# A change to a kernel

A Trainium2 kernel in raw Bass for eight cores. Each change is traced through the code before it is run; then its result is given, and at the end why.

## The inputs

From the reference program:

~~~python
D_MODEL = 1024
BATCH = 8
SEQ = 2048
DEPTH = 2
DEC_BATCH = 128
DEC_SEQ = 4
N_META = 16
D_MIX = D_MODEL
D_MLSTM = D_MIX // 2
D_LRU = D_MIX - D_MLSTM
MLSTM_HEADS = 4
MLSTM_HEAD_DIM = D_MLSTM // MLSTM_HEADS
LRU_BLOCKS = 8
LRU_BLOCK_DIM = D_LRU // LRU_BLOCKS
CONV_WIDTH = 4
LRU_C = 8.0
CHUNK = 64
D_FF = ((8 * D_MODEL // 3 + 127) // 128) * 128
EPS = 1e-6
SPLITS = [D_MLSTM, 2 * D_MLSTM, 3 * D_MLSTM, 4 * D_MLSTM, 4 * D_MLSTM + MLSTM_HEADS,
          4 * D_MLSTM + 2 * MLSTM_HEADS, 4 * D_MLSTM + 2 * MLSTM_HEADS + D_LRU]
D_IN = 4 * D_MLSTM + 2 * MLSTM_HEADS + 2 * D_LRU
def setup_inputs(seed: int = 0) -> dict:
    key = jax.random.key(seed)
    ks = jax.random.split(key, 40)
    f32 = jnp.float32
    def nrm(k, shape, scale):
        return jax.random.normal(k, shape, f32) * scale
    H, dh = MLSTM_HEADS, MLSTM_HEAD_DIM
    a_c = jax.random.uniform(ks[0], (DEPTH, D_LRU), f32, minval=0.9, maxval=0.999)
    s = a_c ** (1.0 / LRU_C)
    lru_lambda = jnp.log(s) - jnp.log1p(-s)
    b_gates = jnp.concatenate([nrm(ks[1], (DEPTH, H), 0.1),
                               3.0 + 3.0 * jax.random.uniform(ks[2], (DEPTH, H), f32)], axis=-1)
    return {
        'x_prompt': nrm(ks[3], (BATCH, SEQ, D_MODEL), 1.0),
        'x_sample': nrm(ks[4], (DEC_BATCH, DEC_SEQ, D_MODEL), 1.0),
        'state_mlstm_C': nrm(ks[5], (DEPTH, DEC_BATCH, H, dh, dh), 0.1),
        'state_mlstm_n': nrm(ks[6], (DEPTH, DEC_BATCH, H, dh), 0.5),
        'state_mlstm_m': nrm(ks[7], (DEPTH, DEC_BATCH, H), 1.0),
        'state_lru_h': nrm(ks[8], (DEPTH, DEC_BATCH, D_LRU), 0.5),
        'state_conv': nrm(ks[9], (DEPTH, DEC_BATCH, CONV_WIDTH - 1, D_LRU), 1.0),
        'meta_tokens': nrm(ks[10], (N_META, D_MODEL), 1.0),
        'g_ff1': 1.0 + nrm(ks[11], (DEPTH, D_MODEL), 0.02),
        'w_ff1_gate': nrm(ks[12], (DEPTH, D_MODEL, D_FF), D_MODEL ** -0.5),
        'w_ff1_up': nrm(ks[13], (DEPTH, D_MODEL, D_FF), D_MODEL ** -0.5),
        'w_ff1_down': nrm(ks[14], (DEPTH, D_FF, D_MODEL), D_FF ** -0.5),
        'g_mix': 1.0 + nrm(ks[15], (DEPTH, D_MODEL), 0.02),
        'w_in': nrm(ks[16], (DEPTH, D_MODEL, D_IN), D_MODEL ** -0.5),
        'b_gates': b_gates,
        'conv_w': nrm(ks[17], (DEPTH, CONV_WIDTH, D_LRU), CONV_WIDTH ** -0.5),
        'conv_b': nrm(ks[18], (DEPTH, D_LRU), 0.02),
        'w_rg_a': nrm(ks[19], (DEPTH, LRU_BLOCKS, LRU_BLOCK_DIM, LRU_BLOCK_DIM), LRU_BLOCK_DIM ** -0.5),
        'b_rg_a': nrm(ks[20], (DEPTH, D_LRU), 0.02),
        'w_rg_x': nrm(ks[21], (DEPTH, LRU_BLOCKS, LRU_BLOCK_DIM, LRU_BLOCK_DIM), LRU_BLOCK_DIM ** -0.5),
        'b_rg_x': nrm(ks[22], (DEPTH, D_LRU), 0.02),
        'lru_lambda': lru_lambda,
        'g_mlstm_out': 1.0 + nrm(ks[23], (DEPTH, D_MLSTM), 0.02),
        'g_lru_out': 1.0 + nrm(ks[24], (DEPTH, D_LRU), 0.02),
        'w_out': nrm(ks[25], (DEPTH, D_MIX, D_MODEL), D_MIX ** -0.5),
        'g_ff2': 1.0 + nrm(ks[26], (DEPTH, D_MODEL), 0.02),
        'w_ff2_gate': nrm(ks[27], (DEPTH, D_MODEL, D_FF), D_MODEL ** -0.5),
        'w_ff2_up': nrm(ks[28], (DEPTH, D_MODEL, D_FF), D_MODEL ** -0.5),
        'w_ff2_down': nrm(ks[29], (DEPTH, D_FF, D_MODEL), D_FF ** -0.5),
        'g_final': 1.0 + nrm(ks[30], (D_MODEL,), 0.02),
    }
~~~

## The kernel

This version passes the check below. Parts that the changes do not touch are left out, as marked.

~~~python
import math
import numpy as np
import concourse.bass as bass
import concourse.mybir as mybir
from concourse.bass_utils import run_bass_kernel_spmd
F32 = mybir.dt.float32
BF16 = mybir.dt.bfloat16
AF = mybir.ActivationFunctionType
ALU = mybir.AluOpType
AX = mybir.AxisListType.X
NCORES = 8
D = 1024
NKC = 8
SEQ = 2048
NMETA = 16
TP = NMETA + SEQ
# ... lines 17 to 19 left out
T = TP + NS
# ... lines 21 to 26 left out
DEPTH = 2
EPS = 1e-6
TILES = [(0, 512), (512, 512), (1024, 512), (1536, 512), (2048, 80)]
NTL = len(TILES)
CHUNKS = [(128 * c, 128) for c in range(16)] + [(2048, 16), (TP, NS)]
NCH = len(CHUNKS)
# ... lines 33 to 35 left out
NR8 = 5
# ... lines 37 to 56 left out
        self.done = sem
# ... lines 58 to 60 left out
    def tick(self, *label):
        self.n += 1
        if label:
            self.labels[label] = self.n
        return 1
    def note(self, *label):
        self.labels[label] = self.n
    def at(self, *label):
        return self.labels.get(label, 0)
    def wait_ge(self, sem, value):
        if value > self.passed.get(id(sem), 0):
            self.passed[id(sem)] = value
            self.e.wait_ge(sem, value)
class Slot:
    def __init__(self, sem):
        self.done = sem
        self.n = 0
    def tick(self):
        self.n += 1
        return 16
# ... lines 81 to 84 left out
def _emit(labels):
# ... lines 86 to 131 left out
    top = [nc.sbuf_base + (-nc.sbuf_base) % 64]
    def SB(nm, shp, dt=F32):
        n = 1
        for s in shp[1:]:
            n *= s
        n *= 2 if dt == BF16 else 4
        t = nc.alloc_sbuf_tensor_at(nm, list(shp), dt, offset=top[0])
        top[0] += n + (-n) % 32
        return t
    ps = [nc.alloc_psum_tensor(f"ps{i}", [128, 512], F32)[:] for i in range(4)]
    num = nc.alloc_psum_tensor("ps45", [128, 2, 512], F32)
    upd = nc.alloc_psum_tensor("ps67", [128, 2, 512], F32)
    ps += [num[:, 0, :], num[:, 1, :], upd[:, 0, :], upd[:, 1, :]]
    num4 = num[:, :, 0:258].rearrange("p g (h e) -> p g h e", e=129)
    upd4 = upd[:, :, 0:258].rearrange("p g (h e) -> p g h e", e=129)
    x = SB("x", [128, NKC, T])
    xn = SB("xn", [128, NKC, T], BF16)
# ... lines 149 to 155 stand in the diff
    tiny = SB("tiny", [128, 1])
    ones_f4 = SB("ones_f4", [H, 128])
    wg = SB("wg", [128, NKC, 36], BF16)
    rs = [SB("rs0", [128, 512]), SB("rs1", [128, 512])]
    wrg = SB("wrg", [128, 2, 4, 128], BF16)
    lruc = SB("lruc", [128, DEPTH, 16])
    stage0 = top[0]
# ... lines 163 to 168 left out
    top[0] = SBUF_END - 1024 - 1056 - 256
# ... lines 170 to 174 left out
    top[0] = stage0
    mixin = SB("m_mixin", [128, H, T], BF16)
    stage1 = top[0]
    top[0] = stage1
# ... lines 179 to 209 left out
    assert top[0] <= keep
    top[0] = qk_at[0]
    qd = [SB(f"s_qd{i}", [128, 16 * 65], BF16) for i in range(3)]
    qn = SB("s_qn", [128, H, 64], BF16)
    assert top[0] <= qk_at[1] - 2 * H * 80 * 2
    top[0] = rows_at
    qd.append(SB("s_qd3", [128, 16 * 65], BF16))
# ... lines 217 to 229 stand in the diff
    car = SB("l_car", [128, 4, 3])
    hcar = SB("l_hcar", [128, 4])
    php = SB("l_php", [128, 4])
    assert top[0] <= keep
# ... lines 234 to 240 left out
    def V(nm, l, j=0, n=1, rows=128):
        o = VOFF[(nm, l)] + j
        return vec[0:rows, o:o + n]
# ... lines 244 to 247 left out
    def w_lr(l, i):
        return l * 32 + 17 + i
    def w_s(l, i):
        return l * 32 + 15 + i
# ... lines 252 to 277 left out
    def lru_over(q, l):
        q.wait_ge(act.done, act.at("rsl", l, NTL - 1))
        q.wait_ge(dve.done, dve.at("yl", l, NTL - 1, 3))
# ... lines 281 to 300 left out
        c0, n = CHUNKS[c]
# ... lines 302 to 310 left out
    def turn(l, *use):
        if use not in turns[l]:
            turns[l].append(use)
        return ps[turns[l].index(use) % 8]
    def bank_freed(l, *use):
# ... lines 316 to 319 left out
        if kind == "px":
            return act.done, act.at("xes" if t == NTL - 1 else "xet", l, *turns[l][k][1:])
        if kind == "out":
            return dve.done, dve.at("xo", l, *turns[l][k][1:])
        if kind == "nmm":
# ... lines 325 to 337 stand in the diff
            pe.wait_ge(dve.done, dve.at("F+", key[0] - 1, 2 * NPC - 1))
        for kc in range(NKC):
            i = pe.e.matmul(pt[:, 0:n], lhsT=ones_b, rhs=xn[:, kc, c0:c0 + n], start=(kc == 0), stop=(kc == NKC - 1))
        i.then_inc(pe.done, pe.tick("nmm", key, ti))
    def before(l, f):
        return (l, 0) if f == 1 else (l - 1, 1)
# ... lines 344 to 350 stand in the diff
        return first + sum(20 * len(p) + 8 * NTL for p in GROUPS[:g])
    def ffn_freed(l, f, k):
# ... lines 353 to 361 left out
            return dve.done, dve.at("x+", l, f, g, k - 2 * U)
        if k % 2 == 1:
# ... lines 364 to 370 stand in the diff
            pe.wait_ge(dve.done, dve.at("xo", l, NTL - 1, NKC - 1))
        for g, pairs in enumerate(GROUPS):
# ... lines 373 to 375 left out
            for ti, (c0, n) in enumerate(TILES):
                for jl in range(nj):
                    jp, jj = pairs[jl // 2], jl % 2
# ... lines 379 to 383 left out
                    if g == 0 and jl == 0:
                        pe.wait_ge(dve.done, dve.at("xn", (l, f), ti))
# ... lines 386 to 423 left out
    def pe_gate_rows(l, t):
        c0, n = TILES[t]
# ... lines 426 to 428 left out
        pe.wait_ge(dve.done, dve.at("xn", (l, "mix"), t))
        for kc in range(NKC):
# ... lines 431 to 450 left out
        c0, n = TILES[t]
# ... lines 452 to 465 left out
        c0, n, t, lo, s = chunk(c)
# ... lines 467 to 475 left out
        c0, n, t, lo, s = chunk(c)
# ... lines 477 to 488 left out
        c0, n, t, lo, s = chunk(c)
# ... lines 490 to 495 left out
        c0, n, t, lo, s = chunk(c)
# ... lines 497 to 520 left out
        c0, n, t, lo, s = chunk(c)
# ... lines 522 to 531 left out
        c0, n, t, lo, s = chunk(c)
# ... lines 533 to 586 left out
    def pe_lru_in(l, t, cc):
        c0, n = TILES[t]
        wt = R8[w_lr(l, cc // 2) % NR8]
        o_ = (cc % 2) * 256
        px, py = turn(l, "px", t, cc), turn(l, "gelu", t, cc)
        pe.wait_ge(*r8_has(w_lr(l, cc // 2)))
        pe.wait_ge(*bank_freed(l, "px", t, cc))
        for kc in range(NKC):
            k = pe.e.matmul(px[:, 0:n], lhsT=wt[:, kc, o_:o_ + 128], rhs=xn[:, kc, c0:c0 + n], start=(kc == 0),
# ... lines 596 to 598 left out
        for kc in range(NKC):
            k = pe.e.matmul(py[:, 0:n], lhsT=wt[:, kc, o_ + 128:o_ + 256], rhs=xn[:, kc, c0:c0 + n], start=(kc == 0),
                            stop=(kc == NKC - 1))
        k.then_inc(pe.done, pe.tick("py", l, t, cc))
# ... lines 603 to 616 stand in the diff
        ph = turn(l, "rln", t)
        pe.wait_ge(*bank_freed(l, "rln", t))
        for cc in range(4):
            pe.wait_ge(act.done, act.at("sqh", l, t, cc))
            k = pe.e.matmul(ph[:, 0:n], lhsT=ones_b, rhs=xn[:, 4 + cc, c0:c0 + n], start=(cc == 0), stop=(cc == 3))
        k.then_inc(pe.done, pe.tick("hss", l, t))
    def pe_out(l, t, m):
        c0, n = TILES[t]
        wt = R8[w_out(l, m // 4) % NR8]
        pt = turn(l, "out", t, m)
        pe.wait_ge(*r8_has(w_out(l, m // 4)))
        pe.wait_ge(*bank_freed(l, "out", t, m))
        pe.wait_ge(dve.done, dve.at("yl", l, t, 3))
        for kc in range(NKC):
            k = pe.e.matmul(pt[:, 0:n], lhsT=wt[:, kc, (m % 4) * 128:(m % 4 + 1) * 128],
                            rhs=mixin[:, kc, c0:c0 + n] if kc < 4 else xn[:, kc - 4, c0:c0 + n], start=(kc == 0),
                            stop=(kc == NKC - 1))
        k.then_inc(pe.done, pe.tick("out", l, t, m))
        if t == NTL - 1 and m % 4 == 3:
# ... lines 636 to 659 stand in the diff
            pe_ffn(l, 0)
            pe_heads(l)
            pe_lru(l)
            pe_ffn(l, 1)
    def norm_before(key):
        l, f = key
        return (l, 0) if f == "mix" else ((l, "mix") if f == 1 else (l - 1, 1))
    def act_square(key, ti):
        c0, n = TILES[ti]
        if key[1] == 1:
            act.wait_ge(dve.done, dve.at("xo", key[0], ti, NKC - 1))
        elif key == (0, 0):
            act.wait_ge(d_x[ti].done, 16)
        else:
            l, f = (key[0], 0) if key[1] == "mix" else (key[0] - 1, 1)
            act.wait_ge(dve.done, dve.at("x+", l, f, LASTG, ti * NKC + NKC - 1))
        act.e.activation(out=xn[:, :, c0:c0 + n], in_=x[:, :, c0:c0 + n], func=AF.Square).then_inc(
            act.done, act.tick("sq", key, ti))
    def act_root(key, ti):
        c0, n = TILES[ti]
        b = ti % 2
        act.wait_ge(pe.done, pe.at("nmm", key, ti))
        if ti >= 2:
            act.wait_ge(dve.done, dve.at("xn", key, ti - 2))
        elif key != (0, 0):
            act.wait_ge(dve.done, dve.at("xn", norm_before(key), NTL - 1 - b))
        act.e.activation(out=rs[b][:, 0:n], in_=norm_bank(key, ti)[:, 0:n], func=AF.Ln, scale=1.0 / D,
                         bias=epsc[:, 0:1]).then_inc(act.done, act.tick("nln", key, ti))
        act.wait_ge(act.done, act.n)
# ... lines 689 to 695 stand in the diff
            nj = 2 * len(pairs)
            b0 = ffn_base(l, f, g)
            for ti, (c0, n) in enumerate(TILES):
                for jl in range(nj):
                    u = ti * nj + jl
                    if g == 0 and leads(l, f) and ti + 1 < NTL and jl == 0:
                        act_square((l, f), ti + 1)
# ... lines 703 to 711 left out
                    act.e.activation(out=sg[u % 2][:, 0:n], in_=ps[(b0 + 2 * u) % 7][:, 0:n], func=AF.Silu).then_inc(
# ... lines 713 to 715 left out
        for ti in range(NTL):
# ... lines 717 to 762 left out
    def act_q(l, t, h):
        n = TILES[t][1]
        act.wait_ge(pe.done, pe.at("pq", l, t, h))
        if t >= 2:
            act.wait_ge(pe.done, pe.at("num", l, 4 * t - 5))
# ... lines 768 to 800 left out
    def act_num_squares(l, c):
        n = chunk(c)[1]
        act.wait_ge(pe.done, pe.at("num", l, c))
# ... lines 804 to 808 left out
        c0, n, t, lo, s = chunk(c)
# ... lines 810 to 813 left out
    def act_heads(l):
        states_over(act, l)
        act.wait_ge(pe.done, pe.at("gmm", l, 0))
        act.e.mul(out=nbf[:], in_=V("b_f", l, rows=H), mul=-1.0).then_inc(act.done, act.tick())
# ... lines 818 to 851 left out
    def act_lru_copy(l, t, cc):
        c0, n = TILES[t]
        npr = min(n, TP - c0)
        px = turn(l, "px", t, cc)
        act.wait_ge(pe.done, pe.at("px", l, t, cc))
        if t > 0 or cc >= 2:
            back = (t, cc - 2) if cc >= 2 else (t - 1, cc + 2)
            act.wait_ge(dve.done, dve.at("xc", l, *back))
            act.wait_ge(pool.done, pool.at("car", l, *back))
        act.e.activation(out=xet[cc % 2][:, 3:3 + npr], in_=px[:, 0:npr], func=AF.Copy).then_inc(
            act.done, act.tick("xet", l, t, cc))
        if t == NTL - 1:
            act.e.activation(out=xes[:, cc, 3:7, :], in_=px[:, npr:n].rearrange("p (t b) -> p t b", b=NSQ),
                             func=AF.Copy).then_inc(act.done, act.tick("xes", l, t, cc))
    def act_lru_gelu(l, t, cc):
        n = TILES[t][1]
        py = turn(l, "gelu", t, cc)
        act.wait_ge(pe.done, pe.at("py", l, t, cc))
        if t > 0:
            act.wait_ge(dve.done, dve.at("hgl", l, t - 1, cc))
        act.e.activation(out=glb[:, cc, 0:n], in_=py[:, 0:n], func=AF.Gelu_apprx_tanh).then_inc(
            act.done, act.tick("gelu", l, t, cc))
    def act_lru_gates(l, t, cc):
        n = TILES[t][1]
# ... lines 876 to 882 stand in the diff
        act.e.activation(out=gi[:, cc, 0:n], in_=pi_[:, 0:n], func=AF.Tanh, bias=lruc[:, l, 12 + cc:13 + cc],
                         scale=0.5).then_inc(act.done, act.tick("ti", l, t, cc))
    def act_lru_decay(l, t, cc):
# ... lines 886 to 892 stand in the diff
        act.e.activation(out=gr[:, cc, 0:n], in_=gr[:, cc, 0:n], func=AF.Exp, bias=lruc[:, l, cc:cc + 1],
                         scale=lruc[:, l, cc:cc + 1]).then_inc(act.done, act.tick("a", l, t, cc))
        act.wait_ge(act.done, act.at("a2", l, t, cc))
        act.e.activation(out=w[:, 0:n], in_=w[:, 0:n], func=AF.Ln, scale=-1.0, bias=1.0).then_inc(
            act.done, act.tick("1-a2", l, t, cc))
        act.wait_ge(act.done, act.at("1-a2", l, t, cc))
        act.e.activation(out=w[:, 0:n], in_=w[:, 0:n], func=AF.Exp, scale=0.5, bias=lnh[:, 0:1]).then_inc(
            act.done, act.tick("root", l, t, cc))
    def act_lru_square(l, t, cc):
        c0, n = TILES[t]
        act.wait_ge(dve.done, dve.at("h", l, t, cc))
        act.wait_ge(pe.done, pe.at("py", l, t, 3))
        act.e.activation(out=xn[:, 4 + cc, c0:c0 + n], in_=gi[:, cc, 0:n], func=AF.Square).then_inc(
            act.done, act.tick("sqh", l, t, cc))
    def act_lru_root(l, t):
        n = TILES[t][1]
        act.wait_ge(pe.done, pe.at("hss", l, t))
        if t > 0:
            act.wait_ge(dve.done, dve.at("yl", l, t - 1, 3))
        act.e.activation(out=rsl[:, 0:n], in_=turn(l, "rln", t)[:, 0:n], func=AF.Ln, scale=1.0 / DLRU,
                         bias=epsc[:, 0:1]).then_inc(act.done, act.tick("rln", l, t))
        act.wait_ge(act.done, act.at("rln", l, t))
        act.e.activation(out=rsl[:, 0:n], in_=rsl[:, 0:n], func=AF.Exp, scale=-0.5).then_inc(
# ... lines 916 to 953 stand in the diff
        for l in range(DEPTH):
            sc = lruc[:, l, 4:8]
            act.e.activation(out=sc, in_=V("lru_lambda", l, 0, 4), func=AF.Exp, scale=-1.0).then_inc(act.done, act.tick())
# ... lines 957 to 962 left out
            act.e.mul(out=lruc[:, l, 8:12], in_=V("b_rg_a", l, 0, 4), mul=0.5).then_inc(act.done, act.tick())
            act.e.mul(out=lruc[:, l, 12:16], in_=V("b_rg_x", l, 0, 4), mul=0.5).then_inc(act.done, act.tick())
# ... lines 965 to 970 left out
    def dve_norm(key, ti, kc):
        c0, n = TILES[ti]
        l, f = key
        g = V("g_final", 0, kc) if f == "end" else V("g_mix" if f == "mix" else ("g_ff1" if f == 0 else "g_ff2"), l, kc)
        dve.wait_ge(act.done, act.at("rs", key, ti))
        dve.e.scalar_tensor_tensor(out=(x if f == "end" else xn)[:, kc, c0:c0 + n], in0=x[:, kc, c0:c0 + n], scalar=g,
# ... lines 977 to 983 stand in the diff
            nj = 2 * len(pairs)
            U = nj * NTL
            b0 = ffn_base(l, f, g)
            for ti, (c0, n) in enumerate(TILES):
                for jl in range(nj):
                    u = ti * nj + jl
# ... lines 990 to 995 left out
                    elif (l, f) != (0, 0):
                        dve.wait_ge(pe.done, pe.at("down", *before(l, f), LASTG, ti * NKC + NKC - 1))
                    dve.e.tensor_tensor(out=hg[:, jl, c0:c0 + n], in0=sg[u % 2][:, 0:n],
                                        in1=ps[(b0 + 2 * u + 1) % 7][:, 0:n], op=ALU.mult).then_inc(
                        dve.done, dve.tick("hg", l, f, g, u))
                    if f == 1 and g == 1 and u == 0:
# ... lines 1002 to 1009 stand in the diff
                    d = ti * NKC + m
                    dve.wait_ge(pe.done, pe.at("down", l, f, g, d))
                    if g > 0:
                        dve.wait_ge(dve.done, dve.at("x+", l, f, g - 1, d))
                    dve.e.scalar_tensor_tensor(out=x[:, m, c0:c0 + n], in0=ps[(b0 + 2 * U + d) % 7][:, 0:n], scalar=0.5,
                                               in1=x[:, m, c0:c0 + n], op0=ALU.mult, op1=ALU.add).then_inc(
# ... lines 1016 to 1019 left out
        for ti in (3, 4) if f == 1 else ():
            for kc in range(NKC):
                dve_norm(key_after(l, f), ti, kc)
    def dve_gate_sums(l, t):
        v = dve.e
        c0, n = TILES[t]
        npr = min(n, TP - c0)
# ... lines 1027 to 1031 left out
        v.tensor_tensor_scan(out=R3[:, 0:npr], data0=R2[0:H, 0:npr], data1=R2[0:H, 0:npr],
                             initial=0.0 if t == 0 else fcar[:, 0:1], op0=ALU.add, op1=ALU.max).then_inc(
            dve.done, dve.tick())
        if t == NTL - 1:
            v.tensor_copy(out=R3[:, npr:npr + NSQ], in_=R2[0:H, npr:npr + NSQ]).then_inc(dve.done, dve.tick())
            for st in range(1, NST):
                s0 = npr + NSQ * st
                dve.wait_ge(dve.done, dve.n)
                v.tensor_tensor(out=R3[:, s0:s0 + NSQ], in0=R3[:, s0 - NSQ:s0], in1=R2[0:H, s0:s0 + NSQ],
                                op=ALU.add).then_inc(dve.done, dve.tick())
        dve.wait_ge(dve.done, dve.n)
        v.tensor_copy(out=fcar[:], in_=R3[:, npr - 1:npr]).then_inc(dve.done, dve.tick())
        v.tensor_tensor(out=R1[:, 0:n], in0=R1[:, 0:n], in1=R3[:, 0:n], op=ALU.add).then_inc(dve.done, dve.tick())
# ... lines 1045 to 1047 left out
    def dve_gate_rows(l, t):
        v = dve.e
        c0, n = TILES[t]
        npr = min(n, TP - c0)
# ... lines 1052 to 1058 left out
        if t == NTL - 1:
            sv = lambda Rt: Rt[:, npr:n].rearrange("p (t b) -> p t b", b=NSQ)
            dve.wait_ge(d_m0.done, 16 * (l + 1))
            v.tensor_tensor(out=mnx[:], in0=R1[:, npr:npr + NSQ], in1=m0[:], op=ALU.max).then_inc(dve.done, dve.tick())
# ... lines 1063 to 1082 left out
    def dve_gate_decays(l, t):
# ... lines 1084 to 1087 left out
        dve.e.tensor_tensor(out=dce[:, :, 0:nd], in0=dcr[:, 0:nd].unsqueeze(1).to_broadcast([H, H, nd]),
                            in1=ident_f[0:H, 0:H].unsqueeze(2).to_broadcast([H, H, nd]), op=ALU.mult).then_inc(
# ... lines 1090 to 1098 left out
        c0, n, t, lo, s = chunk(c)
# ... lines 1100 to 1108 left out
        c0, n, t, lo, s = chunk(c)
# ... lines 1110 to 1127 left out
        c0, n, t, lo, s = chunk(c)
# ... lines 1129 to 1156 left out
    def dve_sample_q(l):
        v = dve.e
        c0, n, t, lo, s = chunk(NCH - 1)
# ... lines 1160 to 1166 left out
        for h in range(H):
            dve.wait_ge(act.done, act.at("q", l, t, h))
            qh = qT(t, h, lo, n)
            v.tensor_tensor(out=qd[h][:].rearrange("p (b u) -> p b u", u=65)[:, :, 0:64:16],
                            in0=qh.rearrange("p (t b) -> p b t", b=NSQ),
                            in1=dcs[:, h, :].unsqueeze(2).to_broadcast([128, NSQ, NST]), op=ALU.mult).then_inc(
                dve.done, dve.tick())
        dve.wait_ge(dve.done, dve.at("nT*", l))
        for h in range(H):
            v.tensor_tensor(out=qn[:, h, :].rearrange("p (t b) -> p t b", b=NSQ),
                            in0=qT(t, h, lo, n).rearrange("p (t b) -> p t b", b=NSQ),
                            in1=nT[:, h, :].unsqueeze(1).to_broadcast([128, NST, NSQ]), op=ALU.mult).then_inc(
                dve.done, dve.tick("qn", l))
    def dve_state_v(l, p):
# ... lines 1181 to 1183 left out
        dve.e.tensor_tensor(out=vwe[:], in0=vwx[0:NS, h, 0:128].unsqueeze(1).to_broadcast([NS, 8, 128]),
                            in1=ind_f[:, 8 * hf:8 * hf + 8].unsqueeze(2).to_broadcast([NS, 8, 128]),
                            op=ALU.mult).then_inc(dve.done, dve.tick("vwe", l, p))
    def dve_state(l, k):
# ... lines 1188 to 1192 left out
        v.tensor_tensor(out=F4, in0=F4, in1=dck[:, h, b0:b0 + 4].unsqueeze(2).to_broadcast([128, 4, 128]),
                        op=ALU.mult).then_inc(dve.done, dve.tick("F*", l, k))
        dve.wait_ge(dve.done, dve.at("F*", l, k))
        dve.wait_ge(pe.done, pe.at("uF", l, k))
        v.tensor_tensor(out=F4, in0=F4, in1=ps[7].rearrange("p (b e) -> p b e", e=128), op=ALU.add).then_inc(
# ... lines 1198 to 1200 left out
    def dve_heads(l):
# ... lines 1202 to 1207 left out
        for kc in range(NKC):
# ... lines 1209 to 1213 left out
        for kc in range(NKC):
# ... lines 1215 to 1238 left out
        v.tensor_tensor(out=nTo[:], in0=nT[:], in1=ps[3][:, 0:H * NSQ].rearrange("p (h b) -> p h b", b=NSQ),
                        op=ALU.add).then_inc(dve.done, dve.tick("nT", l))
        dve_columns(l, NCH - 1)
        dve_hmt(l, NCH - 1)
        stage_end(dve, l, "heads")
        dve.wait_ge(dve.done, dve.n)
    def dve_conv(l, t, cc):
# ... lines 1246 to 1259 stand in the diff
            dve.wait_ge(dve.done, dve.n)
            v.scalar_tensor_tensor(out=xo[:, 0:npr], in0=xe[:, 3 - k:3 - k + npr], scalar=cw(3 - k), in1=xo[:, 0:npr],
                                   op0=ALU.mult, op1=ALU.add).then_inc(dve.done, dve.tick("xc", l, t, cc))
        if t == NTL - 1:
            xcs = xo[:, npr:n].rearrange("p (t b) -> p t b", b=NSQ)
            dve.wait_ge(act.done, act.at("xes", l, t, cc))
            v.tensor_scalar(out=xcs, in0=xes[:, cc, 3:7, :], scalar1=cw(3), scalar2=V("conv_b", l, cc),
                            op0=ALU.mult, op1=ALU.add).then_inc(dve.done, dve.tick())
            for k in range(1, 4):
                dve.wait_ge(dve.done, dve.n)
                v.scalar_tensor_tensor(out=xcs, in0=xes[:, cc, 3 - k:7 - k, :], scalar=cw(3 - k), in1=xcs,
                                       op0=ALU.mult, op1=ALU.add).then_inc(dve.done, dve.tick("xc", l, t, cc))
    def dve_gated(l, t, cc):
# ... lines 1273 to 1290 stand in the diff
    def dve_sample_steps(l, t):
        npr = TP - TILES[t][0]
        dve.wait_ge(d_h0s.done, 16 * (l + 1))
        for st in range(NST):
            s0 = npr + NSQ * st
            prev = h0s[:] if st == 0 else gi[:, :, s0 - NSQ:s0]
            dve.wait_ge(dve.done, dve.n)
            dve.e.tensor_tensor(out=gr[:, :, s0:s0 + NSQ], in0=gr[:, :, s0:s0 + NSQ], in1=prev, op=ALU.mult).then_inc(
                dve.done, dve.tick())
            dve.wait_ge(dve.done, dve.n)
            dve.e.tensor_tensor(out=gi[:, :, s0:s0 + NSQ], in0=gi[:, :, s0:s0 + NSQ], in1=gr[:, :, s0:s0 + NSQ],
# ... lines 1302 to 1371 stand in the diff
        dve.wait_ge(d_vec.done, 16)
        v.tensor_copy(out=cb[:, 0:320], in_=cf[:, 0:320]).then_inc(dve.done, dve.tick())
# ... lines 1374 to 1385 left out
    def pool_r8(i, src, to=None):
        if i >= NR8:
            pool.wait_ge(pe.done, pe.at("used8", i - NR8))
        pool.e.dma_start(out=R8[i % NR8][:] if to is None else to, in_=src).then_inc(d_r8[i % NR8].done, d_r8[i % NR8].tick())
    asked = [0]
    def pool_items(last):
        for i in range(asked[0], min(last + 1, DEPTH * 32)):
            l, k = i // 32, i % 32
            if k < 11:
                pool_r8(i, wgu_d[l, 0, k])
            elif k < 15:
                pool_r8(i, win_d[l, k - 11])
            elif k < 17:
                pool_r8(i, sCT_d[l, 2 * (k - 15):2 * (k - 15) + 2].rearrange("h p b e -> p h b e"), states(i))
            elif k < 19:
                pool_r8(i, wlr_d[l, k - 17])
            elif k < 21:
                pool_r8(i, wout_d[l, k - 19])
            else:
                pool_r8(i, wgu_d[l, 1, k - 21])
        asked[0] = max(asked[0], last + 1)
    def pool_heads(l):
# ... lines 1408 to 1410 left out
        for c in range(NCH):
            c0, n, t, lo, s = chunk(c)
            if 12 <= c < 15:
                pool.wait_ge(pe.done, pe.at("num", l, 11))
# ... lines 1415 to 1425 left out
            if 0 < c < NCH - 1:
                pool.wait_ge(dve.done, dve.at("C", l, c - 1))
                p_.tensor_tensor(out=C[:], in0=C[:], in1=dcp[:, t % 2, :, s:s + 1].to_broadcast([128, H, 129]),
                                 op=ALU.mult).then_inc(pool.done, pool.tick("Cs", l, c))
                pool.wait_ge(pool.done, pool.at("Cs", l, c))
                pool.wait_ge(pe.done, pe.at("num", l, c - 1))
                p_.tensor_copy(out=Cb[:], in_=C[:]).then_inc(pool.done, pool.tick("Cb", l, c))
# ... lines 1433 to 1459 stand in the diff
        p.tensor_copy(out=hs_o[:], in_=gi[:, :, npr + 48:npr + 64]).then_inc(pool.done, pool.tick("lru", l))
    def pool_ffn(l, f):
        if f == 1:
            lru_over(pool, l)
        for g, pairs in enumerate(GROUPS):
# ... lines 1465 to 1473 left out
    def pool_program():
# ... lines 1475 to 1477 left out
        pool.e.dma_start(out=wrg[:], in_=wrg_d[0]).then_inc(d_wrg.done, d_wrg.tick())
        pool.e.dma_start(out=wg[:], in_=wgt_d[0]).then_inc(d_wg.done, d_wg.tick())
        for l in range(DEPTH):
# ... lines 1481 to 1483 left out
                pool.wait_ge(pe.done, pe.at("gmm", l, NTL - 1))
                pool.e.dma_start(out=wg[:], in_=wgt_d[l + 1]).then_inc(d_wg.done, d_wg.tick())
# ... lines 1486 to 1493 stand in the diff
            pool_ffn(l, 1)
    def sp_state_in(l, p):
# ... lines 1496 to 1511 left out
    def sp_heads(l):
# ... lines 1513 to 1520 left out
        sp.wait_ge(dve.done, dve.at("C", l, NCH - 2))
# ... lines 1522 to 1524 left out
    def sp_program():
        sp.e.dma_start(out=vec[:], in_=vec_d).then_inc(d_vec.done, d_vec.tick())
        sp.e.dma_start(out=cf[:], in_=cf_d).then_inc(d_cf.done, d_cf.tick())
        for ti, (c0, n) in enumerate(TILES):
# ... lines 1529 to 1531 left out
        for l in range(DEPTH):
# ... lines 1533 to 1536 left out
            sp.wait_ge(pool.done, pool.at("car", l, NTL - 1, 3))
            sp.e.dma_start(out=pcv_d[l], in_=car[:]).then_inc(d_pcv.done, d_pcv.tick())
# ... lines 1539 to 1544 left out
        for ti, (c0, n) in enumerate(TILES):
            sp.wait_ge(dve.done, dve.at("xn", (DEPTH, "end"), ti))
# ... lines 1547 to 1551 left out
        for ti in range(NTL):
# ... lines 1553 to 1570 left out
def _prep_shared(W):
# ... lines 1572 to 1590 left out
    for cc in range(4):
# ... lines 1592 to 1595 left out
    wrg = np.zeros((DEPTH, 128, 2, 4, 128), np.float32)
    for gi, nm in enumerate(("w_rg_a", "w_rg_x")):
# ... lines 1598 to 1676 left out
~~~

## The check

Each version is built for the chip and then run in the instruction-level simulator with its race detector on. The run must end, and the outputs must be finite and agree with the reference within bounds. A version can fail by a data race, a semaphore race, a deadlock, NaN or inf, wrong values, a read of memory that it has not written, or a refusal by the build. The simulator fills memory that was never written with NaN and refuses most reads of bytes that still belong to an earlier tile.

## Change 1, to the kernel above

~~~diff
--- before.py
+++ after.py
@@ -149,7 +149,11 @@
     vec = SB("vec", [128, NV])
     cf = SB("cf", [128, 512])
     cb = SB("cb", [128, 448], BF16)
-    R8 = [SB(f"r8_{i}", [128, NKC, 512], BF16) for i in range(NR8)]
+    r8_at = []
+    R8 = []
+    for i in range(NR8):
+        r8_at.append(top[0])
+        R8.append(SB(f"r8_{i}", [128, NKC, 512], BF16))
     epsc = SB("epsc", [128, 1])
     lnh = SB("lnh", [128, 1])
     lnk = SB("lnk", [128, 1])
@@ -217,13 +221,14 @@
     assert top[0] <= rows_at + 4096
     top[0] = stage1
     xet = [SB(f"l_xet{i}", [128, 3 + 512]) for i in range(2)]
-    xc = [SB(f"l_xc{i}", [128, 512]) for i in range(2)]
-    xcb = [SB(f"l_xcb{i}", [128, 512], BF16) for i in range(2)]
+    xc = [SB(f"l_xc{i}", [128, 512]) for i in range(4)]
     gr = SB("l_gr", [128, 4, 512])
     gi = SB("l_gi", [128, 4, 512])
     tmp = [SB(f"l_tmp{i}", [128, 512]) for i in range(2)]
     glb = SB("l_glb", [128, 4, 512], BF16)
-    rsl = SB("l_rsl", [128, 512])
+    rsl = rs[1]
+    hgl = [nc.alloc_sbuf_tensor_at(f"l_hgl{l}", [128, 4, 512], F32, offset=r8_at[(l * 32 + 16) % NR8])
+           for l in range(DEPTH)]
     xes = SB("l_xes", [128, 4, 7, NSQ])
     h0s = SB("l_h0s", [128, 4, NSQ])
     hs_o = SB("l_hso", [128, 4, NSQ])
@@ -325,13 +330,13 @@
             return act.done, act.at("nln", (l, 1), t)
         return act.done, act.at(kind, l, *turns[l][k][1:])
     def norm_bank(key, ti):
-        return turn(key[0], "nmm", ti) if key[1] == 1 and ti < 3 else ps[7]
+        return turn(key[0], "nmm", ti) if key[1] == 1 and ti == 0 else ps[7]
     def pe_norm(key, ti):
         c0, n = TILES[ti]
         pt = norm_bank(key, ti)
-        if key[1] == 1 and ti < 3:
+        if key[1] == 1 and ti == 0:
             pe.wait_ge(*bank_freed(key[0], "nmm", ti))
-        elif ti > 0 and (key[1] != 1 or ti > 3):
+        elif ti > (1 if key[1] == 1 else 0):
             pe.wait_ge(act.done, act.at("nln", key, ti - 1))
         pe.wait_ge(act.done, act.at("sq", key, ti))
         if ti == 0 and key[1] != 1 and key[0] >= 1:
@@ -344,7 +349,7 @@
     def key_after(l, f):
         return (l, "mix") if f == 0 else ((l + 1, 0) if l + 1 < DEPTH else (DEPTH, "end"))
     def leads(l, f):
-        return (l, f) == (0, 0)
+        return f == 1 or l == 0
     FFN_TURNS = sum(20 * len(p) + 8 * NTL for p in GROUPS)
     def ffn_base(l, f, g):
         first = FFN_TURNS if (l, f) == (1, 0) else 0
@@ -364,7 +369,7 @@
             return dve.done, dve.at("hg", l, f, g, k // 2)
         return act.done, act.at("sg", l, f, g, k // 2)
     def pe_ffn(l, f):
-        if leads(l, f):
+        if (l, f) == (0, 0):
             pe_norm((l, f), 0)
         if f == 1:
             lru_over(pe, l)
@@ -603,14 +608,14 @@
         if t == NTL - 1 and cc % 2 == 1:
             pe.note("used8", w_lr(l, cc // 2))
     def pe_lru_gates(l, t, cc):
-        n = TILES[t][1]
+        c0, n = TILES[t]
         pa, pi_ = turn(l, "tr", t, cc), turn(l, "ti", t, cc)
         pe.wait_ge(*bank_freed(l, "tr", t, cc))
         pe.wait_ge(pool.done, pool.at("xcb", l, t, cc))
-        pe.e.matmul(pa[:, 0:n], lhsT=wrg[:, 0, cc, :], rhs=xcb[cc % 2][:, 0:n], start=True, stop=True).then_inc(
+        pe.e.matmul(pa[:, 0:n], lhsT=wrg[:, 0, cc, :], rhs=xn[:, cc, c0:c0 + n], start=True, stop=True).then_inc(
             pe.done, pe.tick("pa", l, t, cc))
         pe.wait_ge(*bank_freed(l, "ti", t, cc))
-        pe.e.matmul(pi_[:, 0:n], lhsT=wrg[:, 1, cc, :], rhs=xcb[cc % 2][:, 0:n], start=True, stop=True).then_inc(
+        pe.e.matmul(pi_[:, 0:n], lhsT=wrg[:, 1, cc, :], rhs=xn[:, cc, c0:c0 + n], start=True, stop=True).then_inc(
             pe.done, pe.tick("pi", l, t, cc))
     def pe_lru_norm(l, t):
         c0, n = TILES[t]
@@ -636,24 +641,34 @@
             pe.note("used8", w_out(l, m // 4))
     def pe_lru(l):
         pe.wait_ge(d_wrg.done, 16 * (l + 1))
-        for t in range(NTL + 1):
+        for t in range(NTL):
             for cc in range(4):
-                if t < NTL:
-                    pe_lru_in(l, t, cc)
-                if t > 0 and cc == (1 if t < NTL else 0):
-                    pe_lru_norm(l, t - 1)
-                if t < NTL and cc > 0:
-                    pe_lru_gates(l, t, cc - 1)
+                pe_lru_in(l, t, cc)
+            if t == NTL - 1:
+                pe_norm((l, 1), 0)
+            if t > 1:
+                pe_out(l, t - 2, 0)
+                pe_out(l, t - 2, 1)
+            pe_lru_gates(l, t, 0)
+            if t > 1:
+                pe_out(l, t - 2, 2)
+            pe_lru_gates(l, t, 1)
+            if t > 1:
+                pe_out(l, t - 2, 3)
+            pe_lru_gates(l, t, 2)
+            pe_lru_gates(l, t, 3)
             if t > 0:
-                pe_out(l, t - 1, 0)
-                pe_out(l, t - 1, 1)
-            if t < NTL:
-                pe_lru_gates(l, t, 3)
-            if 2 <= t < NTL:
-                pe_norm((l, 1), t - 2)
-            if t > 0:
-                for m in range(2, NKC):
-                    pe_out(l, t - 1, m)
+                pe_lru_norm(l, t - 1)
+            if t > 1:
+                for m in range(4, NKC):
+                    pe_out(l, t - 2, m)
+        for m in range(4):
+            pe_out(l, NTL - 2, m)
+        pe_lru_norm(l, NTL - 1)
+        for m in range(4, NKC):
+            pe_out(l, NTL - 2, m)
+        for m in range(NKC):
+            pe_out(l, NTL - 1, m)
     def pe_program():
         pe.wait_ge(dve.done, dve.at("const"))
         for l in range(DEPTH):
@@ -689,7 +704,7 @@
         act.e.activation(out=rs[b][:, 0:n], in_=rs[b][:, 0:n], func=AF.Exp, scale=-0.5).then_inc(
             act.done, act.tick("rs", key, ti))
     def act_ffn(l, f):
-        if leads(l, f):
+        if (l, f) == (0, 0):
             act_square((l, f), 0)
             act_root((l, f), 0)
         for g, pairs in enumerate(GROUPS):
@@ -876,7 +891,9 @@
         pa, pi_ = turn(l, "tr", t, cc), turn(l, "ti", t, cc)
         act.wait_ge(pe.done, pe.at("pa", l, t, cc))
         if t > 0:
-            act.wait_ge(dve.done, dve.at("yl", l, t - 1, cc))
+            act.wait_ge(dve.done, dve.at("hgl", l, t - 1, cc))
+            act.wait_ge(dve.done, dve.at("hcar", l, t - 1))
+            act.wait_ge(act.done, act.at("sqh", l, t - 1, cc))
         act.e.activation(out=gr[:, cc, 0:n], in_=pa[:, 0:n], func=AF.Tanh, bias=lruc[:, l, 8 + cc:9 + cc],
                          scale=0.5).then_inc(act.done, act.tick("tr", l, t, cc))
         act.wait_ge(pe.done, pe.at("pi", l, t, cc))
@@ -886,7 +903,7 @@
         n = TILES[t][1]
         w = tmp[cc % 2]
         if t > 0 or cc >= 2:
-            act.wait_ge(dve.done, dve.at("gm", l, *((t, cc - 2) if cc >= 2 else (t - 1, cc + 2))))
+            act.wait_ge(pool.done, pool.at("gm", l, *((t, cc - 2) if cc >= 2 else (t - 1, cc + 2))))
         act.wait_ge(act.done, act.at("tr", l, t, cc))
         act.e.activation(out=w[:, 0:n], in_=gr[:, cc, 0:n], func=AF.Exp, bias=lruc[:, l, 4 + cc:5 + cc],
                          scale=lruc[:, l, 4 + cc:5 + cc]).then_inc(act.done, act.tick("a2", l, t, cc))
@@ -916,38 +933,39 @@
             act.done, act.tick("rsl", l, t))
     def act_lru(l):
         act.wait_ge(d_xes.done, 16 * (l + 1))
-        act_lru_copy(l, 0, 0)
-        act_lru_copy(l, 0, 1)
         for t in range(NTL):
+            if t > 0:
+                act_lru_decay(l, t - 1, 2)
+            act_lru_copy(l, t, 0)
+            if t > 0:
+                act_lru_decay(l, t - 1, 3)
+                act_lru_square(l, t - 1, 0)
+                act_lru_square(l, t - 1, 1)
+            act_lru_copy(l, t, 1)
             act_lru_gelu(l, t, 0)
             act_lru_gelu(l, t, 1)
             act_lru_copy(l, t, 2)
-            act_lru_gates(l, t, 0)
+            if t > 0:
+                act_lru_square(l, t - 1, 2)
+                act_lru_square(l, t - 1, 3)
             act_lru_gelu(l, t, 2)
             act_lru_copy(l, t, 3)
-            act_lru_gates(l, t, 1)
             act_lru_gelu(l, t, 3)
-            if t >= 2:
-                act_square((l, 1), t - 2)
-            act_lru_gates(l, t, 2)
-            act_lru_gates(l, t, 3)
             for cc in range(4):
-                act_lru_decay(l, t, cc)
-                if cc == 1 and t >= 2:
-                    act_root((l, 1), t - 2)
-                if cc >= 1 and t < NTL - 1:
-                    act_lru_square(l, t, cc - 1)
-            if t < NTL - 1:
-                act_lru_copy(l, t + 1, 0)
-                act_lru_square(l, t, 3)
-                act_lru_copy(l, t + 1, 1)
-            else:
-                for cc in range(4):
-                    act_lru_square(l, t, cc)
-            act_lru_root(l, t)
-        for t in (3, 4):
-            act_square((l, 1), t)
-            act_root((l, 1), t)
+                act_lru_gates(l, t, cc)
+            if t == NTL - 1:
+                act_root((l, 1), 0)
+            if t > 0:
+                act_lru_root(l, t - 1)
+            act_lru_decay(l, t, 0)
+            act_lru_decay(l, t, 1)
+            if t == NTL - 2:
+                act_square((l, 1), 0)
+        act_lru_decay(l, NTL - 1, 2)
+        act_lru_decay(l, NTL - 1, 3)
+        for cc in range(4):
+            act_lru_square(l, NTL - 1, cc)
+        act_lru_root(l, NTL - 1)
     def act_program():
         act.wait_ge(d_vec.done, 16)
         act.wait_ge(dve.done, dve.at("const"))
@@ -977,7 +995,7 @@
                                    in1=rs[ti % 2][:, 0:n], op0=ALU.mult, op1=ALU.mult).then_inc(
             dve.done, dve.tick("xn", key, ti))
     def dve_ffn(l, f):
-        if leads(l, f):
+        if (l, f) == (0, 0):
             for kc in range(NKC):
                 dve_norm((l, f), 0, kc)
         for g, pairs in enumerate(GROUPS):
@@ -1002,8 +1020,8 @@
                         dve_state_v(l, 0)
                     if state_half(f, g, ti, jl) is not None:
                         dve_state(l, state_half(f, g, ti, jl))
-                    if g == 0 and leads(l, f) and ti + 1 < NTL and jl >= 2:
-                        for kc in range(2 * (jl - 2), 2 * (jl - 1)):
+                    if g == 0 and leads(l, f) and ti + 1 < NTL and jl in (2, 3, 4):
+                        for kc in range(3 * (jl - 2), min(3 * (jl - 1), NKC)):
                             dve_norm((l, f), ti + 1, kc)
             for ti, (c0, n) in enumerate(TILES):
                 for m in range(NKC):
@@ -1246,14 +1264,13 @@
         v = dve.e
         c0, n = TILES[t]
         npr = min(n, TP - c0)
-        xe, xo = xet[cc % 2], xc[cc % 2]
+        xe, xo = xet[cc % 2], xc[cc]
         cw = lambda j: V("conv_w", l, j * 4 + cc)
         dve.wait_ge(pool.done, pool.at("halo", l, t, cc))
         dve.wait_ge(act.done, act.at("xet", l, t, cc))
-        if t > 0 or cc >= 2:
-            back = (t, cc - 2) if cc >= 2 else (t - 1, cc + 2)
-            dve.wait_ge(pool.done, pool.at("xcb", l, *back))
-            dve.wait_ge(dve.done, dve.at("gx", l, *back))
+        if t > 0:
+            dve.wait_ge(pool.done, pool.at("xcb", l, t - 1, cc))
+            dve.wait_ge(dve.done, dve.at("gx", l, t - 1, cc))
         v.tensor_scalar(out=xo[:, 0:npr], in0=xe[:, 3:3 + npr], scalar1=cw(3), scalar2=V("conv_b", l, cc),
                         op0=ALU.mult, op1=ALU.add).then_inc(dve.done, dve.tick())
         for k in range(1, 4):
@@ -1273,18 +1290,15 @@
         n = TILES[t][1]
         dve.wait_ge(act.done, act.at("ti", l, t, cc))
         dve.wait_ge(dve.done, dve.at("xc", l, t, cc))
-        dve.e.scalar_tensor_tensor(out=gi[:, cc, 0:n], in0=gi[:, cc, 0:n], scalar=1.0, in1=xc[cc % 2][:, 0:n], op0=ALU.add,
+        dve.e.scalar_tensor_tensor(out=gi[:, cc, 0:n], in0=gi[:, cc, 0:n], scalar=1.0, in1=xc[cc][:, 0:n], op0=ALU.add,
                                    op1=ALU.mult).then_inc(dve.done, dve.tick("gx", l, t, cc))
     def dve_scan(l, t, cc):
         c0, n = TILES[t]
         npr = min(n, TP - c0)
-        dve.wait_ge(act.done, act.at("root", l, t, cc))
-        dve.wait_ge(dve.done, dve.at("gx", l, t, cc))
-        dve.e.tensor_tensor(out=gi[:, cc, 0:n], in0=gi[:, cc, 0:n], in1=tmp[cc % 2][:, 0:n], op=ALU.mult).then_inc(
-            dve.done, dve.tick("gm", l, t, cc))
         if t > 0:
             dve.wait_ge(dve.done, dve.at("hcar", l, t - 1))
-        dve.wait_ge(dve.done, dve.at("gm", l, t, cc))
+        dve.wait_ge(act.done, act.at("a", l, t, cc))
+        dve.wait_ge(pool.done, pool.at("gm", l, t, cc))
         dve.e.tensor_tensor_scan(out=gi[:, cc, 0:npr], data0=gr[:, cc, 0:npr], data1=gi[:, cc, 0:npr],
                                  initial=0.0 if t == 0 else hcar[:, cc:cc + 1], op0=ALU.mult, op1=ALU.add).then_inc(
             dve.done, dve.tick("h", l, t, cc))
@@ -1302,70 +1316,87 @@
                                 op=ALU.add).then_inc(dve.done, dve.tick())
         for cc in range(4):
             dve.note("h", l, t, cc)
+    def hgl_at(l, t):
+        return hgl[l] if t < NTL - 1 else gr
     def dve_gate_out(l, t, cc):
         n = TILES[t][1]
         dve.wait_ge(act.done, act.at("gelu", l, t, cc))
         dve.wait_ge(dve.done, dve.at("h", l, t, cc))
-        dve.e.scalar_tensor_tensor(out=gr[:, cc, 0:n], in0=gi[:, cc, 0:n], scalar=V("g_lru_out", l, cc),
+        if t == 0:
+            dve.wait_ge(pe.done, pe.at("num", l, NCH - 1))
+        else:
+            dve.wait_ge(dve.done, dve.at("yl", l, t - 1, cc))
+        dve.e.scalar_tensor_tensor(out=hgl_at(l, t)[:, cc, 0:n], in0=gi[:, cc, 0:n], scalar=V("g_lru_out", l, cc),
                                    in1=glb[:, cc, 0:n], op0=ALU.mult, op1=ALU.mult).then_inc(
             dve.done, dve.tick("hgl", l, t, cc))
     def dve_yl(l, t, cc):
         c0, n = TILES[t]
         dve.wait_ge(act.done, act.at("rsl", l, t))
         dve.wait_ge(dve.done, dve.at("hgl", l, t, cc))
-        dve.e.tensor_tensor(out=xn[:, cc, c0:c0 + n], in0=gr[:, cc, 0:n], in1=rsl[:, 0:n], op=ALU.mult).then_inc(
+        dve.e.tensor_tensor(out=xn[:, cc, c0:c0 + n], in0=hgl_at(l, t)[:, cc, 0:n], in1=rsl[:, 0:n], op=ALU.mult).then_inc(
             dve.done, dve.tick("yl", l, t, cc))
     def dve_out(l, t, m):
         c0, n = TILES[t]
         dve.wait_ge(pe.done, pe.at("out", l, t, m))
         dve.e.tensor_tensor(out=x[:, m, c0:c0 + n], in0=turn(l, "out", t, m)[:, 0:n], in1=x[:, m, c0:c0 + n],
                             op=ALU.add).then_inc(dve.done, dve.tick("xo", l, t, m))
+    def dve_carry(l, t):
+        dve.wait_ge(dve.done, dve.at("h", l, t, 3))
+        dve.e.tensor_copy(out=hcar[:], in_=gi[:, :, TILES[t][1] - 1]).then_inc(dve.done, dve.tick("hcar", l, t))
     def dve_lru(l):
         for t in range(NTL):
+            if t > 0:
+                dve_scan(l, t - 1, 2)
             dve_conv(l, t, 0)
             if t > 0:
-                dve_yl(l, t - 1, 0)
-                dve_yl(l, t - 1, 1)
+                dve_scan(l, t - 1, 3)
+                dve_gate_out(l, t - 1, 2)
+                dve_carry(l, t - 1)
             dve_conv(l, t, 1)
             if t > 0:
-                dve_yl(l, t - 1, 2)
-                dve_yl(l, t - 1, 3)
+                dve_gate_out(l, t - 1, 3)
+            dve_conv(l, t, 2)
+            dve_conv(l, t, 3)
+            if t > 1:
+                for m in range(3):
+                    dve_out(l, t - 2, m)
             dve_gated(l, t, 0)
-            dve_conv(l, t, 2)
             dve_gated(l, t, 1)
-            dve_conv(l, t, 3)
+            if t > 1:
+                dve_out(l, t - 2, 3)
             dve_gated(l, t, 2)
+            dve_gated(l, t, 3)
+            if t > 1:
+                dve_out(l, t - 2, 4)
+                dve_out(l, t - 2, 5)
             if t > 0:
-                dve_out(l, t - 1, 0)
-                dve_out(l, t - 1, 1)
-            dve_gated(l, t, 3)
-            for cc in range(4):
-                dve_scan(l, t, cc)
-                if t > 0:
-                    dve_out(l, t - 1, 2 + cc)
-                if t < NTL - 1:
-                    dve_gate_out(l, t, cc)
-            if t == NTL - 1:
-                dve_sample_steps(l, t)
                 for cc in range(4):
-                    dve_gate_out(l, t, cc)
-            else:
-                dve.wait_ge(dve.done, dve.at("h", l, t, 3))
-                dve.e.tensor_copy(out=hcar[:], in_=gi[:, :, TILES[t][1] - 1]).then_inc(dve.done, dve.tick("hcar", l, t))
-            if t > 0:
-                dve_out(l, t - 1, 6)
-                dve_out(l, t - 1, 7)
-            if t >= 2:
-                for kc in range(NKC):
-                    dve_norm((l, 1), t - 2, kc)
+                    dve_yl(l, t - 1, cc)
+            dve_scan(l, t, 0)
+            if t > 1:
+                dve_out(l, t - 2, 6)
+                dve_out(l, t - 2, 7)
+            if t < NTL - 1:
+                dve_gate_out(l, t, 0)
+            dve_scan(l, t, 1)
+            if t < NTL - 1:
+                dve_gate_out(l, t, 1)
+        dve_scan(l, NTL - 1, 2)
+        dve_scan(l, NTL - 1, 3)
+        dve_sample_steps(l, NTL - 1)
+        for cc in range(4):
+            dve_gate_out(l, NTL - 1, cc)
+        for kc in range(NKC):
+            dve_norm((l, 1), 0, kc)
+            if kc % 2 == 1:
+                dve_out(l, NTL - 2, kc // 2)
         for cc in range(4):
             dve_yl(l, NTL - 1, cc)
+        for m in range(4, NKC):
+            dve_out(l, NTL - 2, m)
         for m in range(NKC):
             dve_out(l, NTL - 1, m)
         dve.wait_ge(dve.done, dve.n)
-        for t in (3, 4):
-            for kc in range(NKC):
-                dve_norm((l, 1), t, kc)
     def dve_program():
         v = dve.e
         dve.wait_ge(d_cf.done, 16)
@@ -1433,27 +1464,52 @@
             pool.wait_ge(act.done, act.at("sig", l, c))
             p_.tensor_tensor(out=sig[c % 2][0:n, :], in0=sig[c % 2][0:n, :], in1=gml[0:n, :], op=ALU.mult).then_inc(
                 pool.done, pool.tick("sg", l, c))
+    def pool_halo(l, t, cc):
+        p = pool.e
+        c0, n = TILES[t]
+        npr = min(n, TP - c0)
+        back = (t, cc - 2) if cc >= 2 else (t - 1, cc + 2)
+        if back[0] >= 0:
+            pool.wait_ge(dve.done, dve.at("xc", l, *back))
+        pool.wait_ge(pool.done, pool.at("car", l, t - 1, cc) if t > 0 else pool.at("car0", l))
+        p.tensor_copy(out=xet[cc % 2][:, 0:3], in_=car[:, cc, :]).then_inc(pool.done, pool.tick("halo", l, t, cc))
+        pool.wait_ge(act.done, act.at("xet", l, t, cc))
+        pool.wait_ge(pool.done, pool.at("halo", l, t, cc))
+        p.tensor_copy(out=car[:, cc, :], in_=xet[cc % 2][:, npr:npr + 3]).then_inc(
+            pool.done, pool.tick("car", l, t, cc))
+    def pool_gate_in(l, t, cc):
+        c0, n = TILES[t]
+        pool.wait_ge(dve.done, dve.at("xc", l, t, cc))
+        pool.wait_ge(pe.done, pe.at("py", l, t, 3))
+        pool.e.tensor_copy(out=xn[:, cc, c0:c0 + n], in_=xc[cc][:, 0:n]).then_inc(
+            pool.done, pool.tick("xcb", l, t, cc))
+    def pool_gated(l, t, cc):
+        n = TILES[t][1]
+        pool.wait_ge(act.done, act.at("root", l, t, cc))
+        pool.wait_ge(dve.done, dve.at("gx", l, t, cc))
+        pool.e.tensor_tensor(out=gi[:, cc, 0:n], in0=gi[:, cc, 0:n], in1=tmp[cc % 2][:, 0:n], op=ALU.mult).then_inc(
+            pool.done, pool.tick("gm", l, t, cc))
     def pool_lru(l):
         p = pool.e
         p.memset(car[:], 0.0).then_inc(pool.done, pool.tick("car0", l))
-        for t, (c0, n) in enumerate(TILES):
-            npr = min(n, TP - c0)
+        for t in range(NTL):
+            if t > 0:
+                pool_gated(l, t - 1, 2)
+            pool_halo(l, t, 0)
+            if t > 0:
+                pool_gated(l, t - 1, 3)
+            pool_halo(l, t, 1)
+            pool_halo(l, t, 2)
+            pool_halo(l, t, 3)
             for cc in range(4):
-                back = (t, cc - 2) if cc >= 2 else (t - 1, cc + 2)
-                if back[0] >= 0:
-                    pool.wait_ge(dve.done, dve.at("xc", l, *back))
-                pool.wait_ge(pool.done, pool.at("car", l, t - 1, cc) if t > 0 else pool.at("car0", l))
-                p.tensor_copy(out=xet[cc % 2][:, 0:3], in_=car[:, cc, :]).then_inc(
-                    pool.done, pool.tick("halo", l, t, cc))
-                pool.wait_ge(act.done, act.at("xet", l, t, cc))
-                pool.wait_ge(pool.done, pool.at("halo", l, t, cc))
-                p.tensor_copy(out=car[:, cc, :], in_=xet[cc % 2][:, npr:npr + 3]).then_inc(
-                    pool.done, pool.tick("car", l, t, cc))
-                pool.wait_ge(dve.done, dve.at("xc", l, t, cc))
-                if back[0] >= 0:
-                    pool.wait_ge(pe.done, pe.at("pi", l, *back))
-                p.tensor_copy(out=xcb[cc % 2][:, 0:n], in_=xc[cc % 2][:, 0:n]).then_inc(
-                    pool.done, pool.tick("xcb", l, t, cc))
+                pool_gate_in(l, t, cc)
+            pool_gated(l, t, 0)
+            pool_gated(l, t, 1)
+        pool.wait_ge(dve.done, dve.at("yl", l, NTL - 2, 3))
+        pool_items(w_s(l, 1) + NR8)
+        pool_items(w_lr(l, 1) + NR8)
+        pool_gated(l, NTL - 1, 2)
+        pool_gated(l, NTL - 1, 3)
         npr = TP - TILES[NTL - 1][0]
         pool.wait_ge(dve.done, dve.at("h", l, NTL - 1, 3))
         p.tensor_copy(out=php[:], in_=gi[:, :, npr - 1]).then_inc(pool.done, pool.tick())
@@ -1486,8 +1542,6 @@
             pool_items(w_s(l, 0) + NR8)
             stage_end(pool, l, "heads")
             pool_lru(l)
-            pool_items(w_s(l, 1) + NR8)
-            pool_items(w_lr(l, 1) + NR8)
             if l + 1 < DEPTH:
                 pool.e.dma_start(out=wrg[:], in_=wrg_d[l + 1]).then_inc(d_wrg.done, d_wrg.tick())
             pool_items(w_out(l, 1) + NR8)
~~~

### Trace

1. The diff, hunk by hunk.
- R8: `r8_at` records the offset of each slot.
- Stage 1: `xc` grows from 2 to 4 tiles, `xcb` goes, `rsl = rs[1]`, and `hgl[l]` aliases R8 slot `(l * 32 + 16) % NR8`.
- `norm_bank`/`pe_norm`: for f = 1 only tile 0 takes a turn bank; the others use `ps[7]`.
- `leads` becomes true for (0,0), (0,1), (1,1); the three FFN prologues keep `(0, 0)` only.
- Gate matmuls read `xn[:, cc, ...]` instead of `xcb`.
- `pe_lru`, `act_lru`, `dve_lru`, `pool_lru` are reordered: outputs lag by two tiles, `gm` moves to Pool, and the carry becomes `dve_carry`.
- Pool's two `pool_items` calls move inside `pool_lru`.

2. Space. `xc` adds 2 × 2048 bytes, `xcb` frees 2 × 1024 and `rsl` frees 2048, so the net is 0. An R8 slot is 8·512·2 = 8192 bytes and `hgl` is 4·512·4 = 8192. `r8_at` is taken from `top[0]` just before `SB` uses the same value, so the alias is exact.

3. Does `hgl` collide with weights? For l = 0 the slot is 1, for l = 1 it is 3. Items 17 to 20 take slots 2, 3, 4, 0, and the next user of slot 1 is item 21. The first `hgl` write waits `pe.at("num", l, NCH - 1)`. Whether that is the last read of item 16 depends on lines left out. The refill follows `pool.wait_ge(dve.done, dve.at("yl", l, NTL - 2, 3))`, and t = 4 uses `gr`, so reads at t = 0 to 3 are finished before the DMA.

4. Does `rsl = rs[1]` race with the norms? `act_root((l, 1), 1)` itself waits only the mix norm of tile 3. It also waits `nmm`, which PE issues in `pe_ffn` after `lru_over(pe, l)`, and that contains `dve.at("yl", l, NTL - 1, 3)`. The last reader of `rsl` is therefore ordered through PE. `act_root((l, 1), 0)` uses `rs[0]`.

5. Gate input in `xn`. Pool writes `xn[:, cc, tile]` after `pe.at("py", l, t, 3)`, the end of that tile's input matmuls. PE reads it after `pool.at("xcb", ...)`. `yl` overwrites it after `rsl`, which follows `hss`, issued after the gate matmuls; matmuls complete in program order by the Trainium skill's TensorE page. Ordered.

6. Pool's new multiply. `gi`, `tmp` are in SBUF, so no PSUM operand reaches Pool. `pool_gated` waits `root` and `gx`; `dve_scan` waits `gm` and now `a`; `act_lru_decay` waits Pool's `gm` before reusing `tmp`. The next tile's gate waits `hgl`, `hcar` and `sqh` before rewriting `gr` and `gi`; `dve_carry` waits `h` of cc 3. Nothing loose.

7. Norm pieces: the old form ran 2 per jl from 2 and passed with 8 in all, so nj is 6 there; jl 2, 3, 4 now give 3, 3, 2 = 8. All eight are covered.

8. Do the bank turns admit the new PE order? A bank is `turns[l].index(use) % 8`, so each use reuses the bank of the use eight earlier, and `bank_freed` must name that one's reader. The opening of `bank_freed` is left out; its printed returns name that reader by `turns[l][k]`.

9. First trips. t = 0 takes px/gelu ×4, then tr/ti ×4: 16 turns. `tr` 0 takes `px` 0's bank, freed by `xet`; fine. t = 1 adds `rln` after `ti` 3; it takes `tr` 0's bank, read already by ACT.

10. Middle trip t = 2 (t = 3 alike), numbering 0–7 as px0, g0, … px3, g3. Then 8 `out` 0, 9 `out` 1, 10–11 tr/ti 0, 12 `out` 2, 13–14 tr/ti 1, 15 `out` 3, 16–17 tr/ti 2, 18–19 tr/ti 3, 20 `rln`, 21–24 `out` 4–7. Turn 16 needs `xo` of `out` 0, which DVE does before `dve_gated(l, t, 0)`. Turn 20 needs `xo` of `out` 2, also there. Turn 23 needs `out` 3, done between gated 1 and 2. For the next tile, `px` 3 needs `xo` 6, behind `scan(t, 0)`, which needs only ACT and Pool work of tile t. No cycle.

11. Last trip t = 4. After the four inputs comes `if t == NTL - 1: pe_norm((l, 1), 0)`, and `norm_bank` takes a turn because ti is 0. The numbering is now 8 nmm, 9 `out(2,0)`, 10 `out(2,1)`, 11–12 tr/ti 0, 13 `out(2,2)`, 14–15 tr/ti 1, 16 `out(2,3)`, 17–18 tr/ti 2.

12. Turn 16 sits on turn 8's bank. So `pe_out(l, 2, 3)` must wait until the norm bank is freed, which the printed branch gives as `return act.done, act.at("nln", (l, 1), t)`. When does ACT issue that `nln`? In `act_lru` at t = 4: `for cc in range(4): act_lru_gates(l, t, cc)` comes first, and only then `act_root((l, 1), 0)`.

13. Can ACT pass the gates first? `act_lru_gates(l, 4, 2)` begins with `act.wait_ge(pe.done, pe.at("pa", l, t, cc))`. PE issues `pa` of cc 2 in `pe_lru_gates(l, t, 2)`, after `pe_out(l, t - 2, 3)`. PE waits for `nln`; ACT, a strict FIFO by the Trainium skill's PSUM page, waits for `pa`, and `nln` stands behind it. Neither advances.

14. Could the wait vanish? `Line.wait_ge` drops a wait only if a higher value was passed. `nln` is numbered after the gates of t = 4, and no earlier PE wait at tile 4 reaches that far: turns 9 to 15 wait on copies, gelus and `xcb`. The wait is emitted. If turns were numbered by another engine, bank order would not match PE's issue; the PE helpers take each turn at issue, and the printed names agree with that.

15. Remaining places. The moved `pool_items` waits `yl(l, 3, 3)`, which comes after the stuck point, so Pool and DVE stall behind it. `ps[7]` for f = 1 tiles 1 to 4 lies outside the `% 7` FFN banks, and PE enters after `xo(l, 4, 7)`. No earlier fault was found.

16. Weighing: buffers and aliases close; the cycle at tile 4 of layer 0 is present on every schedule. The forecast is a deadlock between PE at `pe_out(l, 2, 3)` and ACT at `act_lru_gates(l, 4, 2)`. The remaining doubt lies in the unprinted opening of `bank_freed`.

Verdict before the run: it deadlocks (chance of passing: 6 in 100).

### Result

The version deadlocked.

~~~text
DeadlockException: Deadlock detected!
simulate(): machine quiescent with 5 timeline(s) still parked — deadlock:
  Core 0: PE waits for ACT, ACT waits for PE.
  Core 0: PE is stuck at I-6286 (EventSemaphore, just before kernel.py:636): act_done (Sem101) is 531 and must be >= 536. ACT I-19197 (Activation, kernel.py:897) would add 1, but comes 2 instructions after I-19195, where ACT is stuck; 837 more instructions would add to it.
  Core 0: ACT is stuck at I-19195 (EventSemaphore, just before kernel.py:897): pe_done (Sem100) is 665 and must be >= 667. PE I-6294 (Matmult, kernel.py:636) would add 1, but comes 8 instructions after I-6286, where PE is stuck; 1523 more instructions would add to it.
  Core 0: PL is stuck at I-669 (EventSemaphore, just before kernel.py:1490): act_done (Sem101) is 531 and must be >= 543. ACT I-19197 (Activation, kernel.py:897) would add 1, but comes 2 instructions after I-19195, where ACT is stuck; 837 more instructions would add to it.
  Core 0: DVE is stuck at I-22954 (EventSemaphore, just before kernel.py:1341): pe_done (Sem100) is 665 and must be >= 666. PE I-6294 (Matmult, kernel.py:636) would add 1, but comes 8 instructions after I-6286, where PE is stuck; 1523 more instructions would add to it.
  Core 0: SP is stuck at I-165 (EventSemaphore, just before kernel.py:1596): pool_done (Sem103) is 149 and must be >= 155. PL I-671 (TensorTensor, kernel.py:1490) would add 1, but comes 2 instructions after I-669, where PL is stuck; 160 more instructions would add to it.
~~~

## Trying a fix

Steps 11 to 13 found it: PE's act_done >= 536 is `nln`, five increments past 531, behind four gate activations; ACT's pe_done >= 667 is `pa` of cc 2, behind `out(2,3)`, 666. The early `pe_norm` must take its turn after the gates, leaving ACT's order intact.

~~~diff
--- before.py
+++ after.py
@@ -645,6 +645,4 @@
             for cc in range(4):
                 pe_lru_in(l, t, cc)
-            if t == NTL - 1:
-                pe_norm((l, 1), 0)
             if t > 1:
                 pe_out(l, t - 2, 0)
@@ -658,4 +656,6 @@
             pe_lru_gates(l, t, 2)
             pe_lru_gates(l, t, 3)
+            if t == NTL - 1:
+                pe_norm((l, 1), 0)
             if t > 0:
                 pe_lru_norm(l, t - 1)
~~~

Tile 4 now takes turns 0 to 19 as tile 2 does; the norm is turn 20, on the bank of `tr` 1's predecessor `out(2,2)`, whose `xo` precedes `dve_gated(l, t, 0)`. Turn 28, `out(3,2)`, then waits `nln`, which follows only gates PE has already fed. The tail shows no cycle. The risk is hidden: left-out lines of `pe_ffn` that place the norms of tiles 3 and 4, the unprinted bank order, or the new `hgl` alias. Chance of passing: 66 in 100.

The patched version passed the check.

The run confirms the patched version in the simulator, not run on a chip. The patch cures the fault and keeps the change's orders on ACT, DVE and Pool; it gives up the norm matmuls ahead of the gates. "must take its turn after the gates" is false: beside `pe_out(l, t - 2, 3)`, before or after it, the norm's bank is next used at turn 23 or 24, behind all gates. By the printed code, moving `act_root((l, 1), 0)` ahead of the gates would also break the cycle; none of these alternatives was run.

## Why change 1 failed

The rule comes from the code: a `turn` bank goes to the use eight later, which waits through `bank_freed`; the engine that frees it must not first need something issued behind that use. Before the change, `pe_norm((l, 1), t - 2)` stood after `pe_lru_gates(l, t, 3)`, with every `pa` and `pi` of the tile issued. A chip would hang too (not run): the Trainium skill's hang page names unsatisfiable semaphore waits as a cause.

The trace in hindsight. The forecast was right, by the real cause: steps 11 to 13 decided it.

Step 10 is false in "which needs only ACT and Pool work of tile t": `dve_scan` also waits for `hcar` of t - 1. The absence of a cycle there is unaffected.

Step 15 is false in giving "The moved `pool_items` waits `yl(l, 3, 3)`" as the reason that Pool stalls: Pool stands earlier, in `pool_gated(l, 4, 0)`, waiting for `root`, and has not reached that wait.

Step 14 is false in "only if a higher value was passed": the test `if value > self.passed.get(id(sem), 0)` drops a wait on an equal value too. No earlier PE wait had reached 536, so its conclusion stands.

Steps 8 and 16 left the opening of `bank_freed` open; the failing run settles that its wait is emitted. Step 3 left open whether its wait covers the last read of item 16; the patched version passed without a finding there, but the lines remain unprinted.

To carry over. When a use is inserted into a rotating bank order, renumber the uses behind it and ask, for the use that takes the inserted one's bank and for every use whose bank has shifted, whether the engine that frees that bank must first pass a wait on something that the blocked engine issues after the blocked use, directly or through another engine.
